# A change to a kernel

A Trainium2 kernel in raw Bass. Each change is traced through the code before it is run; then its result is given, and at the end why.

## The inputs

From the reference program:

~~~python
D_MODEL = 1024
BATCH = 1
SEQ = 256
DEPTH = 1
MEM_LEN = 256
EPS = 1e-6
S5_WIDTH = 512
S5_GROUP = 16
S5_GROUPS = S5_WIDTH // S5_GROUP
S5_STATE = 64
SGU_WIDTH = 1024
SGU_HEADS = 8
SGU_HEAD_DIM = SGU_WIDTH // SGU_HEADS
CHUNK = 128
XATTN_HEADS = 4
XATTN_HEAD_DIM = D_MODEL // XATTN_HEADS
D_FF = ((8 * D_MODEL // 3 + 255) // 256) * 256
OFF_U = S5_WIDTH
OFF_V = OFF_U + SGU_WIDTH
OFF_GA = OFF_V + SGU_WIDTH
OFF_GB = OFF_GA + D_MODEL
IN_COLS = OFF_GB + D_MODEL
DEPTH_2 = 2
GRID_W = 64
CTX_LEN = 256
HEAD_DIM = 64
BRANCH_WIDTH = D_MODEL // 2
FOURIER_GROUP_DIM = 64
FOURIER_GROUPS = BRANCH_WIDTH // FOURIER_GROUP_DIM
CONV_WIDTH = BRANCH_WIDTH
CONV_KERNEL = 31
GQA_Q_HEADS = BRANCH_WIDTH // HEAD_DIM
GQA_GROUP = 4
GQA_KV_HEADS = GQA_Q_HEADS // GQA_GROUP
DIFF_QK_DIM = HEAD_DIM
DIFF_V_DIM = 2 * HEAD_DIM
DIFF_HEADS = BRANCH_WIDTH // DIFF_V_DIM
N_BRANCH = 4
FFN_HIDDEN = -(-8 * D_MODEL // (3 * 256)) * 256
ROPE_BASE = 10000.0
Q_BLOCK = 128
LN_EPS = 1e-5
def setup_inputs(seed=0):
    out = dict(first_inputs(seed))
    for name, value in second_inputs(seed + 1).items():
        if name != "x":
            out[name + "_2"] = value
    return out
def setup_inputs(seed=0):
    import zlib
    import numpy as np
    out = dict(_drawn_inputs(seed))
    spreads = {}
    factors = {'mix_norm_g': 4.762,
     's5_lam_re': 8.0,
     's5_lam_im': 3.506,
     's5_log_step': 3.547,
     's5_b_re': 4.925,
     's5_b_im': 4.935,
     's5_c_re': 4.946,
     's5_c_im': 4.872,
     'sgu_ln_g': 8.0,
     'sgu_ln_b': 8.0,
     'sgu_bias': 7.574,
     'xattn_norm_g': 8.0,
     'mem_norm_g': 8.0,
     'ffn_norm_g': 3.892,
     'norm_mix_2': 8.0,
     'conv_b_2': 8.0,
     'conv_ln_g_2': 8.0,
     'conv_ln_b_2': 8.0,
     'q_norm_2': 8.0,
     'k_norm_2': 8.0,
     'lam_q1_2': 4.222,
     'lam_k1_2': 3.076,
     'lam_q2_2': 3.802,
     'lam_k2_2': 5.47,
     'diff_norm_2': 8.0,
     'norm_ffn_2': 6.851,
     'final_norm_2': 2.904}
    for name, (base, spread) in spreads.items():
        noise = np.random.default_rng([zlib.crc32(name.encode()), seed]).standard_normal(out[name].shape)
        drawn = base * np.exp(spread * noise) if base else spread * noise
        out[name] = __import__('jax').numpy.asarray(drawn.astype(out[name].dtype))
    for name, factor in factors.items():
        out[name] = (out[name] * factor).astype(out[name].dtype)
    return out
~~~

## The kernel

This version passes the check below. Parts that the changes do not touch are left out, as marked.

~~~python
from contextlib import ExitStack
import concourse.bass as bass
from concourse import mybir
import numpy as np
F32 = mybir.dt.float32
F32R = mybir.dt.float32r
ALU = mybir.AluOpType
ACT = mybir.ActivationFunctionType
AX = mybir.AxisListType
P = 128
T = 256
D = 1024
DC = D // P
HALF = 512
HC = HALF // P
# ... lines 16 to 34 left out
COLS = {}
def _place_columns():
    at = 0
    for name, rows in (("mix_norm_g", 8), ("mem_norm_g", 8), ("xattn_norm_g", 8), ("ffn_norm_g", 8),
                       ("final_norm_g", 8), ("norm_mix_2", 16), ("norm_ffn_2", 16), ("final_norm_2", 8),
                       ("c_2", 8), ("c_ctx_2", 8), ("s5_d", 4), ("conv_b_2", 8), ("conv_ln_g_2", 8),
                       ("conv_ln_b_2", 8)):
        COLS[name] = at
        at += rows
    return at
NVEC = _place_columns()
FFN_BEHIND = {"c0": ("", "c0"), "x1": ("x1",)}
def schedule():
# ... lines 48 to 51 left out
    for p in ("c0", "x0", "c1", "x1"):
        if p == "c1":
            s += [(p + "kv", 1), (p + "dk", 2)] + feed_forward("x0") + [(p + "dv", 2)]
        else:
            s += [(p + k, n) for k, n in (
                ("conv_u", 2), ("conv_g", 2), ("four", 2), ("q", 2), ("kv", 1), ("dq", 2), ("dk", 2), ("dv", 2),
                ("gate0", 4), ("proj0", 2), ("gate1", 4), ("proj1", 2), ("gate3", 4), ("proj3", 2),
# ... lines 59 to 61 left out
    return s
ROW_KIND = ("proj_a", "ffn_down")
BANKS = {"proj0": ((0, 1), (2, 3)), "gate1": ((0,), (1,), (2,), (0,)), "proj1": ((1, 2), (0, 1)),
# ... lines 65 to 70 stand in the diff
def _number_units():
    at, uses = 0, [0] * 4
    for name, n in schedule():
        FIRST[name], COUNT[name], BANK_USES[name] = at, n, list(uses)
        at += n
        if name[2:] in BANKS:
            for k, banks in enumerate(BANKS[name[2:]]):
                UNIT_USES[name, k] = [(b, uses[b]) for b in banks]
                uses = [x + (b in banks) for b, x in enumerate(uses)]
# ... lines 80 to 83 left out
        else:
            uses = [x + (n - b + 3) // 4 for b, x in enumerate(uses)]
# ... lines 86 to 88 left out
def early_order():
# ... lines 90 to 92 left out
    for b, n in enumerate((4, 3, 3, 4, 3, 3, 4, 4)):
# ... lines 94 to 99 left out
EARLY_AT = {x: i for i, x in enumerate(EARLY)}
DENSE_AT = {x: i for i, x in enumerate([x for x in EARLY if x[0] != "ada"])}
# ... lines 102 to 119 left out
def build(nc, t, out, consts):
    ctx = ExitStack()
    with ctx:
        def sb(name, shape, dt=F32):
            return ctx.enter_context(nc.sbuf_tensor(name, shape, dt))
        def sem(name):
            return ctx.enter_context(nc.semaphore(name))
# ... lines 127 to 167 left out
        cols = sb("cols", [P, NVEC])
# ... lines 169 to 178 left out
        rstd = sb("rstd", [P, T])
        m = sb("m", [P, DC, T])
        gate = sb("gate", [P, DC, T])
# ... lines 182 to 188 left out
        with over:
            b_high = over.enter_context(nc.sbuf_tensor("b_high", [P, HC, T], F32R))
            again = ExitStack()
            with again:
                b_sq = again.enter_context(nc.sbuf_tensor("b_sq", [P, HC, T], F32))
            b_rest = over.enter_context(nc.sbuf_tensor("b_rest", [P, HC, T], F32R))
            again = ExitStack()
            with again:
                work = again.enter_context(nc.sbuf_tensor("work", [P, 9216], F32))
            work_r = over.enter_context(nc.sbuf_tensor("work_r", [P, 9216], F32R))
# ... lines 199 to 206 left out
        acc = work[:, 2176:3200].rearrange("p (c t) -> p c t", c=HC)
# ... lines 208 to 216 left out
        out_high, out_rest = (work_r[:, i:i + 2048].rearrange("p (c t) -> p c t", c=DC) for i in (0, 2048))
# ... lines 218 to 240 left out
        def kind_of(key):
            return key if key == "mem" else key[2:]
# ... lines 243 to 271 left out
        L = ctx.enter_context(nc.psum_tensor("L", [P, 4, 512], F32))
# ... lines 273 to 276 left out
        landed = [sem(f"landed{i}") for i in range(RAW)]
        high_ready, rest_ready, unit_done = sem("high_ready"), sem("rest_ready"), sem("unit_done")
        early_done, early_out = sem("early_done"), sem("early_out")
        ident_in, x_in, mem_in, ctx_in, masks_in, rows_in, braw_in, craw_in = [
            sem(x) for x in ("ident_in", "x_in", "mem_in", "ctx_in", "masks_in", "rows_in", "braw_in", "craw_in")]
        params_turned, params_out, tokens_turned, blocks_turned, blocks_out, mod_turned, sgu_turned, sgu_w_out = [
            sem(x) for x in ("params_turned", "params_out", "tokens_turned", "blocks_turned", "blocks_out", "mod_turned",
                             "sgu_turned", "sgu_w_out")]
        s5_pow, n_again_high, n_again = sem("s5_pow"), sem("n_again_high"), sem("n_again")
        x_out, s5_cblk, s5_add, ln_centred = sem("x_out"), sem("s5_cblk"), sem("s5_add"), sem("ln_centred")
        mid_in = [sem(f"mid_in{i}") for i in range(2)]
        fill_in = [sem(f"fill_in{i}") for i in range(2)]
        mid_done, fill_done, late_rows_in = sem("mid_done"), sem("fill_done"), sem("late_rows_in")
        bank_free = [sem(f"bank_free{i}") for i in range(4)]
        consts_in, params_in = sem("consts_in"), sem("params_in")
        sgu_in, dft_in, lam_in = sem("sgu_in"), sem("dft_in"), sem("lam_in")
        flats_set, dve_step, act_step, pool_step = sem("flats_set"), sem("dve_step"), sem("act_step"), sem("pool_step")
        turned, turned_out = sem("turned"), sem("turned_out")
        sq_ready, sum_ready, ms_ready, root_ready, scaled, n_high_ready, n_ready = [
            sem(x) for x in ("sq_ready", "sum_ready", "ms_ready", "root_ready", "scaled", "n_high_ready", "n_ready")]
        ada_row, ada_rows_in, mod_ready = sem("ada_row"), sem("ada_rows_in"), sem("mod_ready")
        silu_ready = sem("silu_ready")
        s5_act_in, s5_act, s5_coef_rows, s5_coef, s5_blk, s5_tab = [
            sem(x) for x in ("s5_act_in", "s5_act", "s5_coef_rows", "s5_coef", "s5_blk", "s5_tab")]
        s5_bt, s5_bu, s5_rot, s5_scan, s5_w, s5_y, s5_yout, xa_ready = [
            sem(x) for x in ("s5_bt", "s5_bu", "s5_rot", "s5_scan", "s5_w", "s5_y", "s5_yout", "xa_ready")]
        gelu_y, branch_ready, glu_sig, merged = [
            sem(x) for x in ("gelu_y", "branch_ready", "glu_sig", "merged")]
        ln_sum, ln_sq, ln_root, ln_ready, sgu_mm, sgu_out, m_split = [
            sem(x) for x in ("ln_sum", "ln_sq", "ln_root", "ln_ready", "sgu_mm", "sgu_out", "m_split")]
        h_ready, q_ready, k_ready, v_ready, scores, neg_max, expd, probs, probs_T, probs_T_high, attended, o_ready = [
            sem(x) for x in ("h_ready", "q_ready", "k_ready", "v_ready", "scores", "neg_max", "expd", "probs",
                             "probs_T", "probs_T_high", "attended", "o_ready")]
        probs_T_rest, op_high, op_rest = sem("probs_T_rest"), sem("op_high"), sem("op_rest")
        up_act, hid_ready = sem("up_act"), sem("hid_ready")
        z_ready, four1, four1c, four2 = sem("z_ready"), sem("four1"), sem("four1c"), sem("four2")
        conv_a, conv_sig, conv_step, conv_st, conv_stc, conv_root, conv_n = [
            sem(x) for x in ("conv_a", "conv_sig", "conv_step", "conv_st", "conv_stc", "conv_root", "conv_n")]
# ... lines 315 to 323 stand in the diff
        block = ctx.enter_context(nc.Block())
        def col(name, c, n=1):
            return cols[:, COLS[name] + c:COLS[name] + c + n]
# ... lines 327 to 352 left out
        def ahead_high(act, u, last):
# ... lines 354 to 389 left out
        def evacuated(eng, name):
            for b in range(4):
                eng.wait_ge(bank_free[b], after(name, b))
# ... lines 393 to 404 left out
        def ended_at(key, i):
            return [(name, k) for name, k, q in quarters_at(key, i) if q == 3]
        TASKS = {}
# ... lines 408 to 491 left out
        def _(sp):
# ... lines 493 to 547 left out
            def load(u, src, dst=None):
# ... lines 549 to 553 left out
                sp.dma_start(raw[:, slot, :] if dst is None else dst, src).then_inc(landed[slot], 16)
# ... lines 555 to 621 left out
        def _(pool):
            n = [0]
            def link(ins):
                n[0] += 1
                ins.then_inc(pool_step, 1)
                pool.wait_ge(pool_step, n[0])
# ... lines 628 to 651 left out
            def make_table(b):
# ... lines 653 to 670 left out
                pool.sem_inc(s5_tab, 1)
# ... lines 672 to 684 left out
            def other_halves(i, dst, x):
                for b in range(4):
                    pool.dma_start(dst[32 * b:32 * (b + 1)], x[32 * (b ^ 1):32 * (b ^ 1) + 32]).then_inc(half_in[i], 16)
# ... lines 688 to 698 left out
            def doubled_keys(p):
                pool.wait_ge(qk_n, NUM_OF[p] + 1)
                if p in ROPE_OF:
                    pool.wait_ge(d_rot, 4 * ROPE_OF[p] + 4)
                at = T * PASSES[NUM_OF[p]][2]
# ... lines 704 to 709 stand in the diff
                        rotation_operands(key[:2], ROPE_OF[key[:2]])
                    doubled_keys(key[:2])
                for at in range(-1, len(TASKS[key])):
                    for what, h, _, done in SPLITS[key, at]:
                        src = operand(key, what, h)
# ... lines 715 to 720 stand in the diff
                    pool.wait_ge(ada_row, 6)
                    rows_to_columns(pool, 5, late_rows_in)
# ... lines 723 to 727 left out
        def _(pe):
            mm = nc.tensor.matmul
            def begin(u, banks):
                pe.wait_ge(rest_ready, u.count(1))
                for b, n in banks:
                    if not isinstance(n, int) or n > 0:
                        pe.wait_ge(bank_free[b], n)
# ... lines 735 to 737 left out
            def product(dst, wh, wr, xh, xr, first, last, skip=False, weights_move=False):
                ops = ((wh, xh), (wh, xr), (wr, xh)) if not weights_move else ((wh, xh), (wr, xh), (wh, xr))
                for i, (w, x) in enumerate(ops):
                    a, b = (x, w) if weights_move else (w, x)
                    ins = mm(dst, a, b, start=first and i == 0, stop=last and i == 2, skip_group_check=skip)
# ... lines 743 to 823 left out
            def acc_linear(name, xh, xr, before={}):
# ... lines 825 to 828 left out
                def other_banks():
                    for b in range(2, 4):
                        pe.wait_ge(bank_free[b], BANK_USES[name][b])
# ... lines 832 to 862 left out
            def attention(key, before, parts_of, values_of, beside={}, clear={}, between=None, ahead=None):
# ... lines 864 to 945 left out
            def early_cols(x, acts, chunk=None):
                w, bank = early_begin(x)
# ... lines 948 to 958 left out
            def early_rows(x, acts):
                w, bank = early_begin(x)
# ... lines 961 to 1036 left out
            pe.wait_ge(params_in, 16 * (len(COLS) + 1 + 4 + 2 * LAYERS))
            nc.tensor.transpose(L[:, 0, 0:NVEC], par[0:NVEC, 0:P], ident[0:NVEC, 0:NVEC])
# ... lines 1039 to 1051 left out
            ins.then_inc(s5_bt, 1)
            pe.wait_ge(s5_coef, 1)
            token_sums(1, 3)
# ... lines 1055 to 1061 stand in the diff
            pe.wait_ge(s5_blk, 6)
            for q in range(4):
                pe.wait_ge(blocks_out, q + 1)
# ... lines 1065 to 1117 left out
            def turn_modulation(l, bank):
# ... lines 1119 to 1121 left out
                nc.tensor.transpose(M[:, bank, 0:96], ada_rows[0:96, l, :], ident[0:96, 0:96]).then_inc(mod_turned, 1)
# ... lines 1123 to 1146 left out
            cols_linear("mem_o", before={2: lambda: pe.wait_ge(ada_row, ADA_GROUPS)}, chunk=split_chunk(2), xh=out_high, xr=out_rest)
# ... lines 1148 to 1159 left out
            for num, (p, l, s) in enumerate(PASSES):
# ... lines 1161 to 1181 left out
                def q_sums():
# ... lines 1183 to 1188 left out
                    ins.then_inc(qn_sum, 1)
                def turn_v():
                    evacuated(pe, p + "kv")
                    if full:
                        pe.wait_ge(qn_root, nf + 1)
# ... lines 1194 to 1226 left out
                def head_read(k):
                    pe.wait_ge(o_ready, NHEADS[p + "diff"] - DIFF_HEADS + k)
# ... lines 1229 to 1240 left out
                attention(p + "diff", p + "proj0", lambda h, mp, qt: head_parts(HEAD * mp, qt),
                          lambda h, bank: [(bank[:, 0:T], slice(0, P))],
                          {0: lambda: conv_sums(1, acc), 6: lambda: conv_sums(2, b_sq), 14: lambda: head_sums(0)},
                          {0: lambda: pe.wait_ge(conv_n, 3 * nf + 1), 1: lambda: pe.wait_ge(conv_n, 3 * nf + 2),
# ... lines 1245 to 1263 left out
        def _(act):
            A = nc.scalar.activation
            def linear(name, one, beside={}, start=0, until={}):
                def step(u, j, k):
# ... lines 1268 to 1270 left out
                    if one is not None:
                        act.wait_ge(unit_done, u.count(1))
                        ins = one(j, k, u)
                        if ins is not None:
                            ins.then_inc(bank_free[k % 4], 1)
# ... lines 1276 to 1278 left out
            def out_to(name, dst, func=ACT.Copy, scale=1.0, beside={}, start=0):
                linear(name, lambda j, k, u: A(dst[:, 2 * j:2 * j + 2, :].rearrange("p a t -> p (a t)"), L[:, k % 4, :], func,
                                               scale=scale), beside, start)
# ... lines 1282 to 1284 left out
            def squares_of(k, h, b0=0, b1=4):
# ... lines 1286 to 1289 left out
                for b in range(b0, b1):
                    if k in BEFORE_NORM:
                        act.wait_ge(bank_free[b], after(BEFORE_NORM[k], b))
                    A(m[:, 2 * b:2 * b + 2, :], h[:, 2 * b:2 * b + 2, :], ACT.Square).then_inc(sq_ready, 1)
            def root_of(k):
                if k < 2:
                    act.wait_ge(ms_ready, k + 1)
                    A(rstd[:, :], rstd[:, :], ACT.Sqrt).then_inc(root_ready, 1)
                else:
                    act.wait_ge(sum_ready, k + 1)
                    act.wait_ge(scaled, SCALED[k])
                    A(rstd[:, :], M[:, 0, 0:T], ACT.Sqrt, scale=1.0 / D, bias=flat[:, 2:3]).then_inc(root_ready, 1)
            def highs_of(k, shift, c0=0, c1=DC):
                if k not in (2, 4):
                    act.wait_ge(mod_ready, 2 if k in (8, 10, 11, 12) else 1)
                for c in range(c0, c1):
                    act.wait_ge(scaled, SCALED[k] + c + 1)
                    A(n_high[:, c, :], m[:, c, :], ACT.Identity, bias=shift(c)).then_inc(n_high_ready, 1)
# ... lines 1308 to 1314 left out
            def split_high_of(src, sem_, base, scale=1.0, b0=0, b1=4, dst=n_high):
                for b in range(b0, b1):
                    act.wait_ge(sem_, base + b + 1)
# ... lines 1318 to 1324 stand in the diff
                  scale=0.5).then_inc(bank_free[bank], 1)
            def unit_ended(name, k, more=True):
                if name[2:6] == "gate":
# ... lines 1328 to 1330 left out
            def attention(key, beside={}, ahead=None):
                nk = keys_of(key)[1]
                exps, (th, tr) = store_of(key)
                tasks = TASKS[key]
                def split(at, only=None):
                    for what, h, x, _ in SPLITS[key, at]:
                        if only is not None and h != only:
                            continue
# ... lines 1339 to 1344 left out
                def exponentials(i, x):
# ... lines 1346 to 1348 left out
                    if kind_of(key) == "gqa":
                        at, scale = 1, q_scale[:, x["qt"], x["h"]:x["h"] + 1]
                    else:
                        at, scale = 0, 1.0
                    A(exps[i % 3][:, 0:nk], score_bank[x["g"] % 2][:, 0:nk], ACT.Exp, bias=soft[:, x["g"] % 4, at:at + 1],
                      scale=scale, accum_out=soft[:, x["g"] % 4, 2:3]).then_inc(expd, 1)
# ... lines 1355 to 1397 left out
            for name in COLS:
# ... lines 1399 to 1409 left out
            A(rows[:, 9, :], rows[:, 7, :], ACT.Sin, scale=0.5).then_inc(s5_act, 1)
            A(rows[:, 10, :], rows[:, 3, :], ACT.Tanh, scale=0.5).then_inc(s5_act, 1)
# ... lines 1412 to 1416 left out
                A(m[:, 2 * b:2 * b + 2, :].rearrange("p a t -> p (a t)"), M[:, b, :], ACT.Square).then_inc(sq_ready, 1)
            act.wait_ge(craw_in, 16 * 2)
            act.wait_ge(masks_in, 16)
# ... lines 1420 to 1426 stand in the diff
            def ada_out(grp, src):
                if grp:
                    act.wait_ge(ada_rows_in, 16 * 8 * min(grp, 3))
# ... lines 1430 to 1435 left out
                act.sem_inc(ada_row, 1)
            def early(x):
# ... lines 1438 to 1445 left out
                bank = L[:, DENSE_AT[x] % 2, :]
                if name == "zv":
                    A(zv[:, 0, k * T:(k + 1) * T], bank[:, 0:T], ACT.Gelu_apprx_tanh, accum_out=soft[:, 0, k:k + 1])
                    A(zv[:, 1, k * T:(k + 1) * T], bank[:, T:2 * T], ACT.Gelu_apprx_tanh, accum_out=soft[:, 1, k:k + 1]).then_inc(early_out, 1)
                    return
                if name == "mem_v":
                    dst, src = mem_v[:, :, k * T:(k + 1) * T], bank.rearrange("p (a n) -> p a n", a=2)
                else:
                    to = {"xa": xaT, "zu": zu, "mem_k": mem_kT}[name]
                    dst, src = to[:, 2 * k:2 * k + 2, :].rearrange("p a t -> p (a t)"), bank
                A(dst, src, ACT.Gelu_apprx_tanh if name == "zu" else ACT.Copy).then_inc(early_out, 1)
# ... lines 1457 to 1467 left out
            def layer_norm_sums():
                act.wait_ge(ln_sum, 1)
                for a in range(2):
                    A(zv[:, a, :], zv[:, a, :], ACT.Identity, bias=stats[:, a, 1:2]).then_inc(ln_centred, 1)
# ... lines 1472 to 1509 left out
            def glu_out(j, k, u):
                for b in range(2):
                    A(ln_square[:, 512 * b:512 * (b + 1)], L[:, b, :], ACT.Sigmoid).then_inc(bank_free[b], 1)
# ... lines 1513 to 1517 left out
            act.wait_ge(merged, 4)
# ... lines 1519 to 1528 left out
            def mem_q_out(split, first):
                def rounded(j):
                    act.wait_ge(bank_free[j], after("mem_q", j))
# ... lines 1532 to 1549 left out
            def feed_forward(pre):
# ... lines 1551 to 1553 left out
                def one(j, k2, u):
# ... lines 1555 to 1563 left out
                    A(gate[:, 4 * buf:4 * buf + 2, :].rearrange("p a t -> p (a t)"), L[:, k2 % 4, :], ACT.Silu).then_inc(up_act, 1)
# ... lines 1565 to 1573 left out
                with act.Fori(0, n // 4 - 1) as i:
                    for k2 in range(4):
                        ahead_high(act, Unit(first + 4 + k2, i), UNITS)
                        if k2 % 2 == 0:
                            act.wait_ge(unit_done, Unit(first + 4 + k2, i).count(1))
                            act.wait_ge(hid_ready, base + 2 * i + 2 + k2 // 2 - 1)
                            A(gate[:, 2 * k2:2 * k2 + 2, :].rearrange("p a t -> p (a t)"), L[:, k2, :],
                              ACT.Silu).then_inc(up_act, 1)
# ... lines 1582 to 1594 left out
            for num, (p, l, s) in enumerate(PASSES):
# ... lines 1596 to 1602 left out
                def q_roots():
                    act.wait_ge(qn_sum, nf + 1)
                    A(q_scale[:, :, :].rearrange("p a h -> p (a h)"), M[:, 3, 0:16], ACT.Sqrt, scale=1.0 / HEAD, bias=flat[:, 2:3]).then_inc(qn_root, 1)
# ... lines 1606 to 1663 left out
                if not full:
                    continue
                def conv_squares():
                    act.wait_ge(conv_n, 3 * nf + 1)
                    multiplied(act, p + "proj0")
                    A(b_sq[:, :, :], acc, ACT.Square).then_inc(conv_st, 1)
                def conv_sqrt():
                    act.wait_ge(conv_n, 3 * nf + 2)
                    A(rstd[:, :], rstd[:, :], ACT.Sqrt).then_inc(conv_root, 1)
                def conv_silu():
# ... lines 1674 to 1681 stand in the diff
                    act.wait_ge(branch_ready, 2 + 4 * nf + 2)
                    A(acc[:, c, :], oT[:, c, :], ACT.Square).then_inc(on_sq, 1)
                def head_roots():
                    act.wait_ge(on_ms, 2 * nf + 2)
                    A(dq, dq, ACT.Sqrt).then_inc(on_root, 1)
                def heads_high():
# ... lines 1688 to 1694 stand in the diff
                if rx is not None:
# ... lines 1696 to 1702 stand in the diff
                act.wait_ge(o_ready, NHEADS[p + "gqa"])
                multiplied(act, p + "proj3")
                A(b_high[:, :, :], og, ACT.Copy).then_inc(z_ready, 1)
                unit_ended(p + "gate2", 2)
# ... lines 1707 to 1713 stand in the diff
                        squares_of(k, hx if p == "c0" else hc)
                    k = OUT_NORM[p]
# ... lines 1716 to 1722 left out
            for b in range(4):
                half, a = b // 2, b % 2
                act.wait_ge(turned_out, b + 1)
                act.dma_start(out[0, a * P:(a + 1) * P, half * HALF:(half + 1) * HALF],
                              gate[:, 2 * b:2 * b + 2, :].rearrange("p a t -> p (a t)")).then_inc(stored, 16)
            act.wait_ge(stored, 16 * 4)
        @block.vector
        def _(dve):
            V = nc.vector
            n = [0]
            def link(ins):
                n[0] += 1
                ins.then_inc(dve_step, 1)
                dve.wait_ge(dve_step, n[0])
# ... lines 1737 to 1763 left out
            def norm(k, h, gain, shift, split=True, dst=None):
                inverse_root(k)
                if not split:
                    scale_chunks(h, gain, dst=dst)
# ... lines 1768 to 1775 left out
            def turn_out(h, base):
# ... lines 1777 to 1782 left out
                dve.sem_inc(h_ready, 1)
            def n_split(src, count, scale=None, b0=0, b1=4, to_high=n_high, to_rest=n_rest):
                for b in range(b0, b1):
                    dve.wait_ge(n_high_ready, count + b + 1)
                    rest, x, high = to_rest[:, 2 * b:2 * b + 2, :], src[:, 2 * b:2 * b + 2, :], to_high[:, 2 * b:2 * b + 2, :].bitcast(F32)
                    if scale is None:
# ... lines 1789 to 1795 stand in the diff
                for x, (bank, used) in enumerate(UNIT_USES[name, k]):
                    b = 2 * k + x
                    g, mm_ = (y[:, 2 * b:2 * b + 2, :].rearrange("p a t -> p (a t)") for y in (gate, m))
                    if at:
                        (gate_bank, gate_used), = UNIT_USES[owner, b]
                    else:
# ... lines 1802 to 1807 stand in the diff
                    else:
# ... lines 1809 to 1815 stand in the diff
                def one(j, k, u):
                    for o in range(2):
                        ins = V.scalar_tensor_tensor(h[:, 2 * j + o, :], L[:, k % 4, o * T:(o + 1) * T], gain(2 * j + o),
                                                     h[:, 2 * j + o, :], ALU.mult, ALU.add)
                    ins.then_inc(bank_free[k % 4], 1)
                linear(name, one, beside, until=until)
                evacuated(dve, name)
                dve.sem_inc(h_ready, 1)
            def merge_rows(name, first, beside={}):
# ... lines 1825 to 1828 left out
                for b in range(5):
                    if b < 4:
                        V.tensor_tensor(pair(m if first else gate, b), pair(gate, b), L[:, b, :], ALU.mult).then_inc(bank_free[b], 1)
                    if b:
                        dve.wait_ge(bank_free[b - 1], after(name, b - 1))
                        if first:
                            dve.sem_inc(merged, 1)
                        else:
                            V.tensor_tensor(pair(m, b - 1), pair(m, b - 1), pair(gate, b - 1), ALU.add).then_inc(merged, 1)
            def attention(key, out_of, negl=None, beside={}, ahead=None):
                nk = keys_of(key)[1]
                exps, (th, tr) = store_of(key)
                tasks = TASKS[key]
                def negative_max(x):
                    dve.wait_ge(scores, x["g"] + 1)
                    top = V.tensor_reduce(soft[:, x["g"] % 4, 0:1], score_bank[x["g"] % 2][:, 0:nk], AX.X, ALU.max, negate=True)
                    if kind_of(key) == "gqa":
# ... lines 1846 to 1935 left out
            def token_mean(k, bank):
                dve.wait_ge(sum_ready, k + 1)
                V.tensor_scalar(rstd[:, :], L[:, bank, 0:T], 1.0 / D, EPS, ALU.mult, ALU.add).then_inc(ms_ready, 1)
# ... lines 1939 to 1946 left out
            link(V.tensor_tensor(R(10), R(6), R(1), ALU.mult))
            link(V.tensor_tensor(R(9), R(9), R(10), ALU.add))
# ... lines 1949 to 1961 stand in the diff
            def power(lv):
                return doubled[:, :, lv % 4, lv // 4, :]
# ... lines 1964 to 1976 left out
            for k in range(4):
                w = 1 << k
                pc, ps = (doubled[:, i, k].rearrange("p h n -> p (h n)").unsqueeze(1).unsqueeze(3).to_broadcast((P, 2, 2 * TILES, w)) for i in range(2))
# ... lines 1980 to 1987 left out
            up = lambda x: x.unsqueeze(3).to_broadcast((P, 4, 16, 16))
            low = lambda x: x.unsqueeze(2).to_broadcast((P, 4, 16, 16))
# ... lines 1990 to 1998 left out
            dve.sem_inc(s5_pow, 1)
# ... lines 2000 to 2091 left out
            def modulation_out(l, bank):
# ... lines 2093 to 2099 left out
                dve.sem_inc(mod_ready, 1)
            dve.sem_inc(h_ready, 1)
            dve.sem_inc(h_ready, 1)
            linear("gate_b", beside={2: lambda: n_split(zu, NHIGH_EVENTS["yb"], to_high=yb_high, to_rest=yb_rest)})
            def proj_b_out(j, k, u):
                g, mm_ = (x[:, 2 * j:2 * j + 2, :].rearrange("p a t -> p (a t)") for x in (gate, m))
                if j == 0:
                    evacuated(dve, "gate_b")
                V.tensor_tensor(g, g, L[:, k, :], ALU.mult).then_inc(bank_free[k], 1)
                dve.wait_ge(bank_free[k], after("proj_b", k))
                V.tensor_tensor(mm_, mm_, g, ALU.add).then_inc(merged, 1)
# ... lines 2111 to 2148 left out
            def feed_forward(pre):
# ... lines 2150 to 2160 left out
                def pair(i, k2, gates, done):
# ... lines 2162 to 2171 left out
                    dve.sem_inc(bank_free[k2 - 1], 1)
                    dve.sem_inc(bank_free[k2], 1)
# ... lines 2174 to 2200 left out
                else:
# ... lines 2202 to 2206 left out
                    def last_chunks():
                        scale_chunks(hx, last_gain, 3, DC, hx)
                        dve.wait_ge(scaled, SCALED[6] + DC)
                        dve.sem_inc(h_ready, 1)
# ... lines 2211 to 2218 left out
                for b in range(4):
# ... lines 2220 to 2222 left out
                    ins.then_inc(bank_free[b], 1)
                evacuated(dve, name)
                dve.sem_inc(h_ready, 1)
            for num, (p, l, s) in enumerate(PASSES):
# ... lines 2227 to 2241 left out
                def q_scales():
                    dve.wait_ge(qn_root, nf + 1)
# ... lines 2244 to 2261 left out
                def taps_done():
                    dve.wait_ge(conv_step, CONV_STEPS * (nf + 1))
                    dve.sem_inc(conv_st, 1)
# ... lines 2265 to 2267 left out
                def bc(i, w):
                    return rope[:, i, :].unsqueeze(1).to_broadcast((P, w, T))
# ... lines 2270 to 2273 left out
                def rotate(i, x, other, dst):
# ... lines 2275 to 2278 left out
                    V.tensor_tensor(dst, x, other, ALU.add).then_inc(d_rot, 1)
# ... lines 2280 to 2287 left out
                def conv_centre():
                    dve.wait_ge(conv_stc, 2 * nf + 1)
                    link(V.tensor_scalar(rstd[:, :], M[:, 3, T:2 * T], -1.0 / HALF, None, ALU.mult))
                    link(V.tensor_tensor(acc, acc, rstd[:, :].unsqueeze(1).to_broadcast((P, HC, T)), ALU.add))
                    dve.sem_inc(conv_n, 1)
                def conv_mean_square():
                    dve.wait_ge(conv_stc, 2 * nf + 2)
                    V.tensor_scalar(rstd[:, :], M[:, 3, T:2 * T], 1.0 / HALF, LN_EPS, ALU.mult, ALU.add).then_inc(conv_n, 1)
# ... lines 2296 to 2304 stand in the diff
                link(V.memset(conv_in[:, :, 0:PAD], 0.0))
                V.memset(conv_in[:, :, PAD + T:2 * PAD + T], 0.0).then_inc(conv_a, 1)
                linear(p + "conv_u", beside={1: lambda: modulation_out(1, 1)} if p == "c0" else {})
# ... lines 2308 to 2312 left out
                for c in range(HC):
                    V.tensor_scalar(acc[:, c, :], conv_in[:, c, 0:T], tapc[:, l, c:c + 1], col("conv_b_2", 4 * l + c),
# ... lines 2315 to 2322 left out
                def four_merged(j, k, u):
                    merge_unit(p + "proj0", k)
# ... lines 2325 to 2334 left out
                def head_means(c):
                    dve.wait_ge(on_sum, 2 * nf + c // 2 + 1)
                    V.tensor_scalar(dq[:, c:c + 2, :].rearrange("p a t -> p (a t)"), M[:, 3, :], 1.0 / P, EPS,
                                    ALU.mult, ALU.add).then_inc(on_ms, 1)
# ... lines 2339 to 2342 left out
                def heads_normed():
                    head_normed(2)
                    dve.sem_inc(q_ready, 1)
                def heads_split():
# ... lines 2347 to 2353 stand in the diff
                attention(p + "gqa", gqa_out, None, {1: lambda: head_means(2), 4: lambda: head_normed(0),
                                                     5: heads_normed, 7: heads_split})
                dve.wait_ge(z_ready, 5 * nf + 5)
# ... lines 2357 to 2360 left out
                n_split(m[:, :, :], NHIGH_EVENTS[p], 0.5, 0, 2, out_high, out_rest)
                unit_ended(p + "proj2", 1, more=False)
                n_split(m[:, :, :], NHIGH_EVENTS[p], 0.5, 2, 4, out_high, out_rest)
# ... lines 2364 to 2372 left out
            norm(13, hx, lambda c: col("final_norm_2", c), None, split=False)
            for b in range(4):
                dve.wait_ge(turned, 4 + b + 1)
                V.tensor_copy(gate[:, 2 * b:2 * b + 2, :].rearrange("p a t -> p (a t)"), M[:, b, :]).then_inc(turned_out, 1)
_INS = [
# ... lines 2378 to 2381 left out
    "conv_b_2", "conv_ln_g_2", "conv_ln_b_2", "w_conv_2", "q_norm_2", "k_norm_2", "w_gqa_2", "lam_q1_2",
# ... lines 2383 to 2426 left out
~~~

## The check

Each version is built for the chip and then run in the instruction-level simulator with its race detector on. The run must end, and the outputs must be finite and agree with the reference within bounds. A version can fail by a data race, a semaphore race, a deadlock, NaN or inf, wrong values, a read of memory that it has not written, or a refusal by the build. The simulator fills memory that was never written with NaN and refuses most reads of bytes that still belong to an earlier tile.

## Change 1, to the kernel above

~~~diff
--- before.py
+++ after.py
@@ -65,6 +65,7 @@
          "gate3": ((2,), (0,), (1,), (2,)), "proj3": ((0, 1), (2, 0)), "gate2": ((1,), (2,), (0,), (1,)),
          "proj2": ((2, 3), (0, 1))}
 BRANCHES = ("0", "1", "3", "2")
+POOL_ADDS = ("proj1", "proj3")
 def row_kind(name):
     return name in ROW_KIND or name[2:] in ROW_KIND
 FIRST, COUNT, BANK_USES, BANK_AFTER, UNIT_USES = {}, {}, {}, {}, {}
@@ -315,9 +316,10 @@
         qk_sq, qk_sum, qk_ms, qk_root, qk_n, d_rot, kd_in = [
             sem(x) for x in ("qk_sq", "qk_sum", "qk_ms", "qk_root", "qk_n", "d_rot",
                              "kd_in")]
-        qn_sum, qn_root = sem("qn_sum"), sem("qn_root")
+        qn_sum, qn_root, conv_gated = sem("qn_sum"), sem("qn_root"), sem("conv_gated")
         sq_added, ctx_out = sem("sq_added"), sem("ctx_out")
         half_in = [sem(f"half_in_{x}") for x in ("q", "dq", "dk", "k")]
+        pool_added = sem("pool_added")
         on_sq, on_sum, on_ms, on_root = sem("on_sq"), sem("on_sum"), sem("on_ms"), sem("on_root")
         lam_dot, lam_exp = sem("lam_dot"), sem("lam_exp")
         stored, spilled, restored = sem("stored"), sem("spilled"), sem("restored")
@@ -704,6 +706,14 @@
                 for h in range(2):
                     for a in range(2):
                         pool.dma_start(kdup[HEAD * a:HEAD * (a + 1), h, at:at + T], qk[HEAD * h:HEAD * (h + 1), HC, :]).then_inc(kd_in, 16)
+            def add_gated(name, k):
+                if name[2:] not in POOL_ADDS:
+                    return
+                for x, (bank, used) in enumerate(UNIT_USES[name, k]):
+                    b = 2 * k + x
+                    g, mm_ = (y[:, 2 * b:2 * b + 2, :].rearrange("p a t -> p (a t)") for y in (gate, m))
+                    pool.wait_ge(bank_free[bank], used + 1)
+                    nc.gpsimd.tensor_tensor(mm_, mm_, g, ALU.add).then_inc(pool_added, 1)
             for key in TASKS:
                 if key[2:] == "diff":
                     if key[:2] in ROPE_OF:
@@ -715,6 +725,17 @@
                         high, rest = split_of(key, what, h)
                         pool.wait_ge(op_high, done)
                         nc.gpsimd.tensor_tensor(rest, src, high.bitcast(F32), ALU.subtract).then_inc(op_rest, 1)
+                    if kind_of(key) == "diff":
+                        ended = () if at % 2 else (at - 2, at - 1)
+                    else:
+                        ended = (at - 1,)
+                    for end in ended:
+                        for name, k in ended_at(key, end) if end >= -1 else ():
+                            add_gated(name, k)
+                last = len(TASKS[key])
+                for end in (last - 2, last - 1) if kind_of(key) == "diff" else (last - 1,):
+                    for name, k in ended_at(key, end):
+                        add_gated(name, k)
                 for k in NORMS_BEHIND.get(key, ()):
                     add_squares(k)
                 if key == "mem":
@@ -1055,7 +1076,7 @@
             pe.wait_ge(s5_cblk, 4)
             for q in range(4):
                 turn_blocks(q, "c")
-            pe.wait_ge(params_out, 4)
+            pe.wait_ge(params_out, 5)
             modulation(0)
             modulation(1)
             early_cols(("xa", 0), n_x, lambda c: pe.wait_ge(scaled, SCALED[0] + c + 1))
@@ -1318,7 +1339,10 @@
                     A(dst[:, 2 * b:2 * b + 2, :], src[:, 2 * b:2 * b + 2, :], ACT.Copy, scale=scale).then_inc(n_high_ready, 1)
             def gate_out(name, k):
                 nf, at = FULL_OF[name[:2]], BRANCHES.index(name[-1])
-                act.wait_ge(merged, 8 + 16 * nf + (4 * (at - 1) + k + 1 if at else 0))
+                if at < 2:
+                    act.wait_ge(merged, 8 + 8 * nf + (k + 1 if at else 0))
+                else:
+                    act.wait_ge(pool_added, 8 * nf + 4 * (at - 2) + k + 1)
                 act.wait_ge(unit_done, FIRST[name] + k + 1)
                 bank = BANKS[name[2:]][k][0] if at else k
                 A(gate[:, 2 * k:2 * k + 2, :].rearrange("p a t -> p (a t)"), L[:, bank, :], ACT.Tanh,
@@ -1420,7 +1444,7 @@
             for i in range(2):
                 for g in range(2):
                     A(cblk[:, i, :, g, :], craw[:, i, :, :], ACT.Copy, scale=masks[:, 2 * i + g:2 * i + g + 1]).then_inc(s5_cblk, 1)
-            act.wait_ge(params_out, 4)
+            act.wait_ge(params_out, 5)
             for i, name in enumerate(("c_2", "c_ctx_2")):
                 ins = A(silu_c[:, :, i], col(name, 0, DC), ACT.Silu)
             ins.then_inc(silu_ready, 1)
@@ -1674,8 +1698,12 @@
                     act.wait_ge(conv_n, 3 * nf + 3)
                     multiplied(act, p + "proj0")
                     for c in range(HC):
-                        A(acc[:, c, :], acc[:, c, :], ACT.Silu, bias=col("conv_ln_b_2", 4 * l + c)).then_inc(conv_sig, 1)
-                    act.wait_ge(conv_sig, 4 * (nf + 1))
+                        A(acc[:, c, :], acc[:, c, :], ACT.Identity, scale=col("conv_ln_g_2", 4 * l + c),
+                          bias=col("conv_ln_b_2", 4 * l + c)).then_inc(conv_sig, 1)
+                    act.wait_ge(conv_sig, 5 * nf + 4)
+                    A(b_sq[:, :, :], acc, ACT.Tanh).then_inc(conv_sig, 1)
+                def conv_high():
+                    act.wait_ge(conv_gated, nf + 1)
                     A(b_high[:, :, :], acc, ACT.Copy).then_inc(z_ready, 1)
                 def head_square(c):
                     act.wait_ge(o_ready, NHEADS[p + "diff"] - 3 + c)
@@ -1688,7 +1716,7 @@
                     act.wait_ge(q_ready, nf + 1)
                     multiplied(act, p + "proj1")
                     A(b_high[:, :, :], oT, ACT.Copy).then_inc(z_ready, 1)
-                act.wait_ge(merged, 8 + 16 * nf)
+                act.wait_ge(merged, 8 + 8 * nf)
                 out_to(p + "gate0", gate, ACT.Tanh, scale=0.5)
                 linear(p + "proj0", None)
                 act.wait_ge(v_ready, num + 1)
@@ -1696,7 +1724,7 @@
                     act.wait_ge(d_rot, 4 * rx + 4)
                 if p != "x1":
                     act.wait_ge(spilled, 16 * (nf + 1))
-                attention(p + "diff", {2: conv_squares, 8: conv_sqrt, 10: conv_silu,
+                attention(p + "diff", {2: conv_squares, 8: conv_sqrt, 10: conv_silu, 11: conv_high,
                                        13: lambda: (head_square(0), head_square(1)), 15: lambda: head_square(2)})
                 act.wait_ge(kd_in, 64 * (num + 1))
                 attention(p + "gqa", {0: lambda: head_square(3), 3: head_roots, 6: heads_high})
@@ -1707,7 +1735,7 @@
                 unit_ended(p + "gate2", 3)
                 unit_ended(p + "proj2", 0)
                 unit_ended(p + "proj2", 1, more=False)
-                split_high_of(m, merged, 8 + 16 * nf + 12, 0.5, dst=out_high)
+                split_high_of(m, merged, 8 + 8 * nf + 4, 0.5, dst=out_high)
                 if p in OUT_NORM:
                     def squares_behind_merge(k):
                         act.wait_ge(m_split, 4 * (3 + nf) + 4)
@@ -1789,7 +1817,7 @@
                         V.tensor_tensor(rest, x, high, ALU.subtract).then_inc(m_split, 1)
                     else:
                         V.scalar_tensor_tensor(rest, x, scale, high, ALU.mult, ALU.subtract).then_inc(m_split, 1)
-            def merge_unit(name, k):
+            def merge_unit(name, k, adds=True):
                 i = name[-1]
                 at, owner = BRANCHES.index(i), name[:2] + "gate" + i
                 dve.wait_ge(unit_done, FIRST[name] + k + 1)
@@ -1802,6 +1830,8 @@
                         gate_bank, gate_used = b, uses(owner, b)
                     dve.wait_ge(bank_free[gate_bank], gate_used + 1)
                     V.scalar_tensor_tensor(g if at else mm_, g, 1.0, L[:, bank, :], ALU.add, ALU.mult).then_inc(bank_free[bank], 1)
+                    if not adds:
+                        continue
                     dve.wait_ge(bank_free[bank], used + 1)
                     if at:
                         V.tensor_tensor(mm_, mm_, g, ALU.add).then_inc(merged, 1)
@@ -1809,7 +1839,7 @@
                         dve.sem_inc(merged, 1)
             def unit_ended(name, k, more=True):
                 if name[2:6] == "proj":
-                    merge_unit(name, k)
+                    merge_unit(name, k, adds=name[2:] not in POOL_ADDS)
                 if more:
                     ahead_rest(dve, Unit(FIRST[name] + k + 1), UNITS)
             def add_to_h(name, h, gain, beside={}, until={}):
@@ -1949,13 +1979,15 @@
             link(V.tensor_tensor(R(15), R(8), R(14), ALU.mult))
             V.tensor_tensor(R(14), R(9), R(14), ALU.mult).then_inc(s5_coef_rows, 1)
             dve.wait_ge(params_turned, 1)
-            V.tensor_copy(cols[:, :], L[:, 0, 0:NVEC]).then_inc(params_out, 1)
+            conv_cols = COLS["conv_ln_g_2"]
+            V.tensor_copy(cols[:, 0:conv_cols], L[:, 0, 0:conv_cols]).then_inc(params_out, 1)
+            V.tensor_scalar(cols[:, conv_cols:NVEC], L[:, 0, conv_cols:NVEC], 0.5, None, ALU.mult).then_inc(params_out, 1)
             V.tensor_copy(cols2[:, :], L[:, 0, P:P + 6]).then_inc(params_out, 1)
             V.tensor_copy(tapc[:, :, :], L[:, 1, 0:2 * P].rearrange("p (l k) -> p l k", l=2)[:, :, 0:TAPS * HC]).then_inc(params_out, 1)
             V.tensor_copy(b_ada[:, :, :], L[:, 1, 256:352].rearrange("p (l k) -> p l k", l=2)).then_inc(params_out, 1)
             dve.wait_ge(s5_bt, 1)
             V.tensor_copy(s5c, L[:, 3, 0:5 * TILES].rearrange("p (i n) -> p i n", i=5)).then_inc(s5_coef, 1)
-            dve.wait_ge(params_out, 4)
+            dve.wait_ge(params_out, 5)
             dve.wait_ge(root_ready, 1)
             link(V.reciprocal(L[:, 1, 0:T], rstd[:, :]))
             scale_chunks(hx, lambda c: col("mix_norm_g", c), dst=n_x, root=L[:, 1, 0:T])
@@ -2296,9 +2328,10 @@
                 def conv_scale():
                     dve.wait_ge(conv_root, nf + 1)
                     link(V.reciprocal(rstd[:, :], rstd[:, :]))
-                    for c in range(HC):
-                        link(V.scalar_tensor_tensor(acc[:, c, :], acc[:, c, :], col("conv_ln_g_2", 4 * l + c), rstd[:, :], ALU.mult, ALU.mult))
-                    dve.sem_inc(conv_n, 1)
+                    V.tensor_tensor(acc, acc, rstd[:, :].unsqueeze(1).to_broadcast((P, HC, T)), ALU.mult).then_inc(conv_n, 1)
+                def conv_gate():
+                    dve.wait_ge(conv_sig, 5 * nf + 5)
+                    V.scalar_tensor_tensor(acc, b_sq[:, :, :], 1.0, acc, ALU.add, ALU.mult).then_inc(conv_gated, 1)
                 def conv_split():
                     dve.wait_ge(z_ready, 5 * nf + 3)
                     b_split(acc)
@@ -2347,7 +2380,7 @@
                     dve.wait_ge(z_ready, 5 * nf + 4)
                     b_split(oT)
                 attention(p + "diff", lambda h_, bank: V.tensor_copy(oT[:, h_, :], bank[:, 0:T]), lam[:, l, 5:6],
-                          {1: conv_centre, 7: conv_mean_square, 9: conv_scale, 11: conv_split, 15: lambda: head_means(0)})
+                          {1: conv_centre, 7: conv_mean_square, 9: conv_scale, 11: conv_gate, 12: conv_split, 15: lambda: head_means(0)})
                 def gqa_out(h_, bank):
                     a = HEAD * (h_ % 2)
                     return V.tensor_copy(og[a:a + HEAD, h_ // 2, :], bank[0:HEAD, 0:T])
~~~

### Trace

**Step 1, the hunks.**
- `POOL_ADDS = ("proj1", "proj3")`: a new name.
- Semaphores `conv_gated`, `pool_added`: new.
- Pool `add_gated`: waits on `bank_free`, reads `gate`, updates `m`, increments `pool_added`; it is called in the `TASKS` loop at lagged positions.
- `params_out` waits on PE, ACT and DVE: 4 becomes 5.
- `gate_out`, the gate0 wait and the final split: new `merged` constants, with `pool_added` for gate3 and gate2.
- `conv_silu` becomes Identity plus Tanh into `b_sq`; `conv_high` is new at 11.
- `merge_unit`: `adds` flag.
- `cols` copy split in two, the second part times 0.5.
- `conv_scale` merged into one instruction; `conv_gate` at 11; `conv_split` moves from 11 to 12.

**Step 2, the halved columns.** `_place_columns` sums: five vectors of 8 give 40, then 16+16+8 = 80, 8+8 = 96, `s5_d` 4 = 100, `conv_b_2` 100 to 107, `conv_ln_g_2` 108 to 115, `conv_ln_b_2` 116 to 123, NVEC 124. The slice 108:124 holds exactly g and b. The two copies cover 0:124 without a gap. `conv_b_2` is not halved. `tensor_scalar` reads one PSUM tensor with an immediate and writes SBUF, which is legal on VectorE.

DVE increments of `params_out`: two for `cols`, then `cols2`, `tapc`, `b_ada`, five in all. The three printed waits ask for 5. A wait in an omitted line cannot be checked.

**Step 3, the arithmetic of the new SiLU.** `conv_scale` leaves the centred value times 1/std. Identity gives y = (g/2)·n + b/2 = z/2. Then Tanh gives tanh(z/2), and `V.scalar_tensor_tensor(acc, b_sq, 1.0, acc, ALU.add, ALU.mult)` gives (1 + tanh(z/2))·z/2, which is z·sigmoid(z). The value equals the old SiLU. Shapes are [P, 4, 256] on each operand, and scale and bias are [P, 1] columns.

**Step 4, who orders `b_sq`.** `b_sq` is released before `b_rest` is allocated, so the two share bytes. Can the Tanh write land under a reader? Earlier readers are PE's `conv_sums(2, b_sq)` and proj0's use of `b_rest`. DVE's `conv_mean_square` waits `conv_stc, 2 * nf + 2`, then increments `conv_n`, and ACT waits `conv_n, 3 * nf + 3`; that covers the PE sums. `multiplied(act, p + "proj0")` covers the product.

Afterwards `conv_split` overwrites `b_rest`: it waits `z_ready, 5 * nf + 3`, which `conv_high` raises after `conv_gated`, which the reader of `b_sq` itself raises. The chain is complete.

**Step 5, counts of the conv semaphores.** `conv_sig` gains 4 + 1 per full pass. nf=0: ACT waits 4, Tanh makes 5, DVE waits 5. nf=1: the Identities make 9 = 5+4, Tanh 10, DVE waits 10. Last full pass nf=2: 14 and 15. `conv_n` still gains three: centre, mean square, scale. The scale instruction carries its own increment, and the preceding reciprocal is linked, so the Skill's warning that the DRAIN does not make a same-engine read-after-write safe is met. The Identity-to-Tanh read on ACT is closed by `act.wait_ge(conv_sig, 5 * nf + 4)`.

**Step 6, later users of `acc`.** `head_square(0)` at 13 writes `acc`. It waits `branch_ready, 2 + 4 * nf + 2`; the body of `b_split` that raises this is omitted, but the wait existed for the same split. `conv_high`'s read precedes it on ACT and is followed by DVE's wait on `z_ready`, so the split and its increment come after that read.

**Step 7, `merged` counts.** Two layers before the passes give 8. Per full pass, proj0 adds 4 and proj2 adds 4; proj1 and proj3 hit `continue`. nf=0: gate0 waits 8, gate1 unit k waits 9+k, and the final split waits 8+4+b+1 = 13..16. nf=1: gate0 waits 16, gate1 17..20, split 21..24. nf=2: 24, 25..28, 29..32. All agree.

`pool_added`: proj1 gives 8nf+1..4 and proj3 8nf+5..8. BRANCHES puts "3" at 2 and "2" at 3, so gate3 waits 8nf+k+1 and gate2 8nf+4+k+1. Each is the add that last read that gate slice.

**Step 8, is every access of `m` and `gate` ordered across Pool?** proj1, b=0: DVE writes `g` and increments `bank_free[1]`; Pool waits `bank_free[bank], used + 1`, so it sees `g`. `m` slice 0 from proj0: gate1's Tanh waited `merged`, DVE's proj1 merge waited that gate's `bank_free`, and Pool waits on that merge.

Gate3's Tanh into slice 0 waits `pool_added` 1, after Pool's read. Pool's proj3 add reads the `m` it wrote for proj1: the path is `pool_added`, ACT gate3, DVE proj3 merge, `bank_free`, Pool, so the Skill's rule that consecutive Pool instructions are no barrier between cores does not bite. DVE's proj2 add on `m` follows gate2's Tanh, which waited proj3's add. The removed DVE wait only protected the add that moved.

**Step 9, can the Pool wait be met by another use?** `used` is the count of earlier uses of that bank, and PE's `begin` holds a later use behind `bank_free`. Value used+1 therefore comes from this merge, as DVE's own wait assumed.

**Step 10, Pool's coverage of units.** For diff, at=-1 gives `()`; at=0 gives ends -2 (excluded) and -1; at=2 gives 0 and 1; with 16 tasks at=14 gives 12, 13, and the tail gives 14, 15. For gqa, at=0 gives -1, a middle at=7 gives 6, the last at gives len-2, the tail len-1. Each end appears once. Units after gqa are only gate2 and proj2, which `add_gated` does not handle.

**Step 11, deadlock through Pool.** Could gate3 wait for an add that sits behind an `op_high` ACT raises later? Gate3 unit 0 needs proj1 unit 0, which ended eight quarters earlier; gate3 unit 2 needs proj1 unit 1, twelve quarters earlier. Pool lags at most two tasks in diff and one in gqa. `quarters_at` is omitted; 14 units are 56 quarters over some 32 tasks, under two per task on average, which leaves several tasks of slack. No printed line closes a cycle.

**Step 12, the beside positions.** ACT 11 waits DVE 11, which waits ACT 10. DVE must reach beside 11 without needing ACT work placed after ACT's beside 11. The loop bodies of both attentions are omitted. The shift of `conv_split` to 12 also delays proj1's operands; where PE starts proj1 is omitted too. ACT 13 waiting on DVE 12 keeps a gap of one, as in the earlier chain 7, 8, 9, 10. This stays an open risk, not a finding.

**Step 13, weighing.** Values, counts and memory ordering close on printed lines. The riskiest new access is Pool's `m` update beside DVE and ACT, closed by `act.wait_ge(pool_added, 8 * nf + 4 * (at - 2) + k + 1)` together with `pool.wait_ge(bank_free[bank], used + 1)`. A hang from the same-index handshake at 11 is the leading alternative. The forecast is that it passes.

Verdict before the run: it passes the check (chance of passing: 71 in 100).

### Result

The version passed the check. It also gave the right result on a Trainium2 chip.

## Why change 1 passed

A near version failed with a semaphore race:

~~~text
SemaphoreRace: DVE (I-20753) increments semaphore 182:merged from 20 to 21 and is not ordered after Activation (I-16760)'s wait for it >= 19, which can be met by Pool (I-1115) (incremented it to 19) and also by this update: on hardware the wait may pass after either.
~~~

From that version to this one:

~~~diff
--- before.py
+++ after.py
@@ -320,4 +320,5 @@
         sq_added, ctx_out = sem("sq_added"), sem("ctx_out")
         half_in = [sem(f"half_in_{x}") for x in ("q", "dq", "dk", "k")]
+        pool_added = sem("pool_added")
         on_sq, on_sum, on_ms, on_root = sem("on_sq"), sem("on_sum"), sem("on_ms"), sem("on_root")
         lam_dot, lam_exp = sem("lam_dot"), sem("lam_exp")
@@ -713,5 +714,5 @@
                     g, mm_ = (y[:, 2 * b:2 * b + 2, :].rearrange("p a t -> p (a t)") for y in (gate, m))
                     pool.wait_ge(bank_free[bank], used + 1)
-                    nc.gpsimd.tensor_tensor(mm_, mm_, g, ALU.add).then_inc(merged, 1)
+                    nc.gpsimd.tensor_tensor(mm_, mm_, g, ALU.add).then_inc(pool_added, 1)
             for key in TASKS:
                 if key[2:] == "diff":
@@ -1339,5 +1340,8 @@
             def gate_out(name, k):
                 nf, at = FULL_OF[name[:2]], BRANCHES.index(name[-1])
-                act.wait_ge(merged, 8 + 16 * nf + (4 * (at - 1) + k + 1 if at else 0))
+                if at < 2:
+                    act.wait_ge(merged, 8 + 8 * nf + (k + 1 if at else 0))
+                else:
+                    act.wait_ge(pool_added, 8 * nf + 4 * (at - 2) + k + 1)
                 act.wait_ge(unit_done, FIRST[name] + k + 1)
                 bank = BANKS[name[2:]][k][0] if at else k
@@ -1713,5 +1717,5 @@
                     multiplied(act, p + "proj1")
                     A(b_high[:, :, :], oT, ACT.Copy).then_inc(z_ready, 1)
-                act.wait_ge(merged, 8 + 16 * nf)
+                act.wait_ge(merged, 8 + 8 * nf)
                 out_to(p + "gate0", gate, ACT.Tanh, scale=0.5)
                 linear(p + "proj0", None)
@@ -1732,5 +1736,5 @@
                 unit_ended(p + "proj2", 0)
                 unit_ended(p + "proj2", 1, more=False)
-                split_high_of(m, merged, 8 + 16 * nf + 12, 0.5, dst=out_high)
+                split_high_of(m, merged, 8 + 8 * nf + 4, 0.5, dst=out_high)
                 if p in OUT_NORM:
                     def squares_behind_merge(k):
~~~

The easiest place to break is the counting of merge adds, since Pool now does the adds of proj1 and proj3, while DVE keeps those of proj2 and counts proj0's direct writes of `m`. Each count has one incrementing engine: of the two, Pool raises only `pool_added`, by 8 a full pass, and DVE raises `merged`, by 8 a full pass. `act.wait_ge(pool_added, 8 * nf + 4 * (at - 2) + k + 1)` can therefore be met only by Pool's adds.

In the near version Pool's line was `.then_inc(merged, 1)`. For nf=0, `merged` was meant to reach 20 with proj3, and the wait for 19 is gate2 unit 2, meant for Pool's third proj3 add. The named DVE increment, 20 to 21, is likely proj2's first slice. That merge waits for `unit_done` and for the gate bank of gate2 unit 0; proj2 unit 0 takes banks 2 and 3, while gate2 unit 2 uses bank 0. Nothing printed puts it after the wait for 19 or after Pool's third proj3 add, so it could stand in for a missing Pool add. The rule: a wait must not be meetable by a second increment that is ordered neither after the wait nor after the increments that the wait counted.

The final split may still wait on `merged` alone: proj2's adds follow gate2's Tanh, which waited for `pool_added`.

The trace in hindsight. The forecast was right. Steps 7 and 8 decided it: they recounted `merged` and `pool_added` and followed `m` from Pool through ACT and DVE back to Pool. The trace gave each count its adders but never asked whether two engines could meet one wait, which is the near version's fault; step 9 asked it only of `bank_free`.

Step 7 is false in "Two layers before the passes give 8": `DEPTH = 1`, and the two fours are separate branch merges, one being `proj_b_out`. The 8 stands.

Steps 11 and 12 rested on the omitted `quarters_at` and attention loops. The result settles both doubts: no hang in the simulator, and the right result on the chip. Step 6 leaned on the omitted `b_split`.

To carry over. When part of a series of updates moves to another engine, list which engine makes each increment of the shared semaphore and ask whether an increment that is ordered neither after a wait nor after the increments that the wait counted could meet it; separate counts per engine close this, provided each engine's own increments are ordered one after another and every wait constant is recounted.
